# A change to a kernel

A Trainium2 kernel in raw Bass. Each change is traced through the code before it is run; then its result is given, and at the end why.

## The inputs

From the reference program:

~~~python
D_MODEL = 1024
BATCH = 1
SEQ = 512
DEPTH = 2
DEC_BATCH = 8
DEC_SEQ = 16
PAST_LEN = 128
CHUNK = 64
N_EVEN = (DEPTH + 1) // 2
N_ODD = DEPTH // 2
N_HEADS = 8
N_KV_HEADS = 2
Q_PER_KV = N_HEADS // N_KV_HEADS
HEAD_DIM = 64
ATTN_WIDTH = N_HEADS * HEAD_DIM
KV_WIDTH = N_KV_HEADS * HEAD_DIM
WINDOW = 128
WINDOW_CHUNKS = WINDOW // CHUNK
N_BUCKETS = 32
MAX_DISTANCE = 128
CONV_WIDTH = D_MODEL // 2
CONV_K = 3
IN_WIDTH = ATTN_WIDTH + 2 * KV_WIDTH + 3 * CONV_WIDTH
MIX_WIDTH = ATTN_WIDTH + CONV_WIDTH
SPLIT_POINTS = (ATTN_WIDTH, ATTN_WIDTH + KV_WIDTH, ATTN_WIDTH + 2 * KV_WIDTH,
                ATTN_WIDTH + 2 * KV_WIDTH + CONV_WIDTH, ATTN_WIDTH + 2 * KV_WIDTH + 2 * CONV_WIDTH)
POOL_SIZES = (2, 4, 8, 16)
POOL_GROUPS = len(POOL_SIZES)
POOL_GROUP = D_MODEL // POOL_GROUPS
POOL_MAX = max(POOL_SIZES)
D_FF = 2816
EPS = 1e-6
NEG = -1e30
kernel_name = "hybrid_streaming_encoder_step"
_drawn_inputs = setup_inputs
def setup_inputs(seed: int = 0) -> dict:
    key = jax.random.key(seed)
    ks = jax.random.split(key, 20)
    f32 = jnp.float32
    def nrm(k, shape, s):
        return s * jax.random.normal(k, shape, f32)
    lc = min(WINDOW, PAST_LEN)
    return {
        "x_prompt": nrm(ks[0], (BATCH, SEQ, D_MODEL), 1.0),
        "x_sample": nrm(ks[1], (DEC_BATCH, DEC_SEQ, D_MODEL), 1.0),
        "cache_attn_k": nrm(ks[2], (N_EVEN, DEC_BATCH, lc, N_KV_HEADS, HEAD_DIM), 1.0),
        "cache_attn_v": nrm(ks[3], (N_EVEN, DEC_BATCH, lc, N_KV_HEADS, HEAD_DIM), 1.0),
        "cache_conv": nrm(ks[4], (N_EVEN, DEC_BATCH, CONV_K - 1, CONV_WIDTH), 1.0),
        "cache_pool": nrm(ks[5], (N_ODD, DEC_BATCH, POOL_MAX - 1, D_MODEL), 1.0),
        "norm_g": 1.0 + nrm(ks[6], (DEPTH, 3, D_MODEL), 0.05),
        "ffn_w_gate": nrm(ks[7], (DEPTH, 2, D_MODEL, D_FF), D_MODEL ** -0.5),
        "ffn_w_up": nrm(ks[8], (DEPTH, 2, D_MODEL, D_FF), D_MODEL ** -0.5),
        "ffn_w_down": nrm(ks[9], (DEPTH, 2, D_FF, D_MODEL), D_FF ** -0.5),
        "mix_w_in": nrm(ks[10], (N_EVEN, D_MODEL, IN_WIDTH), D_MODEL ** -0.5),
        "mix_w_out": nrm(ks[11], (N_EVEN, MIX_WIDTH, D_MODEL), MIX_WIDTH ** -0.5),
        "conv_w": nrm(ks[12], (N_EVEN, CONV_K, CONV_WIDTH), CONV_K ** -0.5),
        "attn_sinks": nrm(ks[13], (N_EVEN, N_HEADS), 0.5),
        "rel_bias_table": nrm(ks[14], (N_BUCKETS, N_HEADS), 0.5),
        "pool_w": nrm(ks[15], (N_ODD, POOL_GROUPS, POOL_GROUP, POOL_GROUP), POOL_GROUP ** -0.5),
        "pool_scale": 1.0 + nrm(ks[16], (N_ODD, D_MODEL), 0.1),
        "final_norm_g": 1.0 + nrm(ks[17], (D_MODEL,), 0.05),
    }
def setup_inputs(seed=0):
    import zlib
    import numpy as np
    out = dict(_drawn_inputs(seed))
    spreads = {}
    factors = {'attn_sinks': 35.656, 'rel_bias_table': 2.917}
    for name, (base, spread) in spreads.items():
        noise = np.random.default_rng([zlib.crc32(name.encode()), seed]).standard_normal(out[name].shape)
        drawn = base * np.exp(spread * noise) if base else spread * noise
        out[name] = __import__('jax').numpy.asarray(drawn.astype(out[name].dtype))
    for name, factor in factors.items():
        out[name] = (out[name] * factor).astype(out[name].dtype)
    return out
~~~

## The kernel

This version passes the check below. Parts that the changes do not touch are left out, as marked.

~~~python
from contextlib import ExitStack
import numpy as np
import concourse.bass as bass
from concourse import mybir
F32 = mybir.dt.float32
F32R = mybir.dt.float32r
ACT = mybir.ActivationFunctionType
ALU = mybir.AluOpType
AX = mybir.AxisListType
P = 128
D_MODEL, D_FF = 1024, 2816
SEQ, STREAMS, T_NEW = 512, 8, 16
TOKENS = SEQ + STREAMS * T_NEW
HALF = TOKENS // 2
KT = D_MODEL // P
# ... lines 16 to 34 left out
NORM = {"ffn0": 0, "mix": 1, "ffn1": 2, "ffn2": 3, "pool": 4, "ffn3": 5, "end": 6}
SPLIT_NORM = {0: 0, 1: 1, 2: 2, 3: 3, 5: 4}
ROWS_NORM = {4: 0, 6: 1}
AFTER = {"ffn0": "mix", "mix": "ffn1", "ffn1": "ffn2", "ffn2": "pool", "pool": "ffn3", "ffn3": "end"}
V_SCALE, V_CONV, V_ROWS = 56, 64, 76
MIX_CHUNKS = [("kv", 0), ("q", 0), ("q", 1), ("conv", 0), ("conv", 1), ("conv", 2), ("conv", 3), ("gate", 0), ("gate", 1)]
PAIRED = [(a, h) for i in range(4) for h in (0, 1) for a in (2 * i, 2 * i + 1)]
HALVES = [(a, h) for h in (0, 1) for a in range(8)]
MIX_UNITS = [(0, 0), (0, 1)] + [(2 * i + 1 + a, h) for i in range(4) for h in (0, 1) for a in (0, 1)]
ATTN_UNITS = NCHUNK + STREAMS // 2
ROW_TURNS = [(0, 0, P), (1, 0, P), (2, 0, P // 2), (2, P // 2, P), (3, 0, P), (4, 0, P)]
ATTN_FROM = 3
def first_half_count(m):
    return 8 if m in (0, 5) else 14
def first_k(phase):
    return 8 if phase == "mix" else GROUPS[0]
# ... lines 51 to 61 stand in the diff
            body(i)
    if peel_last:
        body(n - 1)
def bucket_one_hot():
    out = np.zeros((NBUCKETS, LINE), np.float32)
    for i in range(LINE - 1):
        rel = i - 191
        n = abs(rel)
        if n < 8:
            b = n
        else:
            b = 8
# ... lines 74 to 88 left out
def build(nc, ins, outs):
# ... lines 90 to 95 left out
    with ExitStack() as stack:
# ... lines 97 to 108 left out
        x = sbuf("x", [P, KT, TOKENS])
        xg_hi = sbuf("xg_hi", [P, KT, TOKENS], F32R)
        xg_lo = sbuf("xg_lo", [P, KT, TOKENS], F32R)
# ... lines 112 to 122 left out
        vec = sbuf("vec", [P, V_ROWS])
# ... lines 124 to 158 left out
        XG_HI, XG_LO = OUT_HI + 16384 + 20480, OUT_HI + 16384 + 2 * 20480
        bands = over("bands", [P, KT, TOKENS], XG_HI)
        xg = over("xg", [P, KT, TOKENS], XG_LO)
# ... lines 162 to 173 left out
        gate_scaled, silu_done, hidden_done, hidden_hi, hidden_lo = (
            sem("gate_scaled"), sem("silu_done"), sem("hidden_done"), sem("hidden_hi"), sem("hidden_lo"))
        out_mm, x_updated = sem("out_mm"), sem("x_updated")
# ... lines 177 to 195 left out
        xg_done, row_sums_mm, row_rms_done, row_rstd_done = sem("xg_done"), sem("row_sums_mm"), sem("row_rms_done"), sem("row_rstd_done")
        rows_turned, rows_left, rows_right = sem("rows_turned"), sem("rows_left"), sem("rows_right")
        kv_stored, conv_stored, rows_stored = sem("kv_stored"), sem("conv_stored"), sem("rows_stored")
        def cols(half, lo=0, hi=HALF):
            return slice(half * HALF + lo, half * HALF + hi)
        def turn_bank(i):
            return (4, 5, 2, 3)[i % 4] if i < KT else 4 + i % 2
# ... lines 203 to 226 left out
        def _(sp):
# ... lines 228 to 276 left out
            def load_ffn(phase, layer, which, next_in, next_out):
                for g in range(3):
                    f0 = sum(GROUPS[:g]) + 2
                    n_in = GROUPS[g] // 2 - (g == 2)
                    steps(sp, n_in, lambda i: load_ffn_in(phase, layer, which, f0 + 2 * i))
                    if g == 2:
                        next_in()
                    steps(sp, 3, lambda i: load_ffn_out(phase, layer, which, g, 2 + 2 * i))
# ... lines 285 to 333 left out
        def _(pe):
# ... lines 335 to 337 left out
                return pe.matmul(dst, w_lo, v_hi, start=False, stop=last)
            def norm_mean(m, half):
                wait(pe, ss_done, 16 * m + (16 if half else first_half_count(m)))
                pe.matmul(psum[:, 6 + half, 0:HALF], mean_w[:], ss[:, half], start=True, stop=True).then_inc(mean_mm, 1)
            def row_sums(r, part):
                m = NORM[("pool", "end")[r]]
                wait(pe, ss_done, 16 * m + (16 if part else 14))
                tokens = [(0, 0, P), (1, 0, P), (2, 0, P // 2)] if part == 0 else [(2, 0, P), (3, 0, P), (4, 0, P)]
                for tile, lo, hi in tokens:
                    last = pe.matmul(psum[lo:hi, sums_bank(r, part), tile:tile + 1],
                                     ss[:].rearrange("p a t -> p (a t)")[:, tile * P + lo:tile * P + hi],
                                     mean_w[:, 0:1], start=True, stop=True)
# ... lines 350 to 362 stand in the diff
            def turn_x(i):
                half, d = i // 8, i % 8
                wait(pe, x_ready, i - (3 if i < KT else 1))
                at = 0
                for tile, lo, hi in (((0, 0, 128), (1, 0, 128), (2, 0, 64)), ((2, 64, 128), (3, 0, 128), (4, 0, 128)))[half]:
                    last = pe.transpose(psum[:, turn_bank(i), at:at + hi - lo], x_nat[lo:hi, tile, d * P:d * P + P], ident[lo:hi, lo:hi])
                    at += hi - lo
                last.then_inc(x_turned, 1)
            def turns_between(j):
                def between(t, k):
                    if j == 0 and t == 0 and k + 4 < KT:
                        turn_x(k + 4)
                    if j == 0 and k == 0:
                        pe.wait_ge(in_split, t + 1)
                    if j == 0 and t == 0:
                        pe.wait_ge(xg_lo_done, k + 1)
                    if j == 0 and (t, k) == (1, 0):
                        norm_mean(0, 0)
                        pe.wait_ge(start_landed[3], 16)
                        pe.wait_ge(start_landed[4], 16)
                    if t != j and k % 2 == 0:
                        turn_x(8 + 4 * j + k // 2)
                return between
            def in_unit(phase, n, slot, j, u, half, between=None):
                if isinstance(u, int) and u == 0:
                    pass
                else:
                    wait(pe, in_split, 2 * n + 2)
                wait(pe, in_read, u - 1)
                for t in range(2):
                    for k in range(8):
                        if between:
                            between(t, k)
                        last = product(psum[:, 2 * j + t, 0:HALF], in_hi[:, slot, t, k], in_lo[:, slot, t, k],
                                       xg_hi[:, k, cols(half)], xg_lo[:, k, cols(half)], k == 0, k == 7)
# ... lines 398 to 409 stand in the diff
            def ffn(phase, index):
                m = NORM[phase]
                for g, gk in enumerate(GROUPS):
                    f0 = sum(GROUPS[:g])
                    def in_body(i, peeled):
                        n = IN_CHUNK[phase] + f0 + 2 * i
                        u = IN_UNIT[phase] + 2 * f0 + 4 * i
                        for q, (j, half) in enumerate(((0, 0), (1, 0), (0, 1), (1, 1))):
                            if peeled and g == 0 and j == 0 and (index, half) != (0, 0):
                                xg_ready(m, half)
                                norm_mean(m, half)
                            if peeled and index == 3 and q == 1:
                                pe.wait_ge(x_updated, OUT_UNIT["ffn3"])
                            in_unit(phase, n + j, (IN_CHUNK[phase] + j) % 2, q % 2, u + q, half,
# ... lines 424 to 445 stand in the diff
            pe.wait_ge(const_landed, 32)
            pe.matmul(psum[0:8, 6, 0:LINE], table[:, :], one_hot[:, :], start=True, stop=True).then_inc(line_mm, 1)
            for tile in (0, 1, 2):
                pe.wait_ge(start_landed[tile], 16)
            for i in range(4):
                turn_x(i)
            pe.wait_ge(dve_ready, 1)
            pe.wait_ge(line_ready, 1)
            ffn("ffn0", 0)
            def scores(t):
                wait(pe, scores_biased, t)
                wait(pe, attn_lo, t - 1)
# ... lines 458 to 517 left out
            for step, (c, half) in enumerate(MIX_UNITS):
                n = IN_CHUNK["mix"] + c
                if step in (0, 1):
                    xg_ready(NORM["mix"], half)
                    norm_mean(NORM["mix"], half)
# ... lines 523 to 562 left out
            for p, (d, half) in enumerate(PAIRED):
# ... lines 564 to 566 left out
                out_unit("mix", OUT_CHUNK["mix"] + d, d, 8, OUT_UNIT["mix"] + p, half, None)
            ffn("ffn1", 1)
            ffn("ffn2", 2)
            def band(i):
                half, d = i // KT, i % KT
# ... lines 572 to 576 left out
                if i == 2:
                    pe.wait_ge(x_updated, OUT_UNIT["pool"])
                if i == KT:
# ... lines 580 to 584 left out
                own, first, spill = (bands[:, 2 * g, HALF + lo:HALF + hi] for lo, hi in ((0, P), (P, 2 * P), (2 * P, 2 * P + HIST)))
# ... lines 586 to 592 left out
                for q, (rows, matrix, at) in enumerate(parts):
                    last = pe.matmul(dst[:, at:at + matrix.shape[1]], rows, matrix, start=(q == 0), stop=(q == 4))
                last.then_inc(band_mm, 1)
            def pool_product(p):
                half, d = p // KT, p % KT
# ... lines 598 to 600 left out
                wait(pe, x_updated, OUT_UNIT["pool"] + p - 1)
                pe.wait_ge(band_lo, KT * half + 2 * g + 2)
                for k in range(2):
                    block_at = (g * 2 + k) * 2 + d % 2
                    last = product(psum[:, 2 + p % 2, 0:HALF], in_hi[:, n % 2, block_at // 8, block_at % 8],
                                   in_lo[:, n % 2, block_at // 8, block_at % 8],
                                   a_hi[:, g * 2 + k, cols(half)], a_lo[:, g * 2 + k, cols(half)], k == 0, k == 1)
                last.then_inc(out_mm, 1)
            for i in range(2 * KT + 3):
                if i == 3:
                    row_sums(0, 1)
                if i in (4, 5, 6):
                    turn_rows(0, i - 1)
                if i < 2 * KT:
                    band(i)
# ... lines 616 to 624 stand in the diff
                act.wait_ge(mean_mm, 2 * SPLIT_NORM[m] + half + 1)
                act.activation(rstd[:, half], psum[:, 6 + half, 0:HALF], ACT.Sqrt, bias=eps[:, 0:1]).then_inc(rms_done, 1)
            def row_rms(r, part):
                act.wait_ge(row_sums_mm, 2 * r + part + 1)
                bank = sums_bank(r, part)
                for rows, c in row_stats(part):
                    last = act.activation(row_rstd[rows, c], psum[rows, bank, c], ACT.Sqrt, bias=eps[rows, 0:1])
                last.then_inc(row_rms_done, 1)
            def rows_out(r, i):
                tile, lo, hi = ROW_TURNS[i]
                act.wait_ge(rows_turned, 6 * r + i + 1)
                act.wait_ge(row_rstd_done, 2 * r + (1 if i < 3 else 2))
                act.activation((h_rows, y_nat)[r][lo:hi, tile, 0:512], psum[lo:hi, 2 * rows_pair(r, i)], ACT.Copy,
                               scale=row_rstd[lo:hi, tile:tile + 1]).then_inc(rows_left, 1)
# ... lines 639 to 649 left out
            def toward_norm(m, p, d, half, v):
                act.wait_ge(x_updated, v + 1)
                wait(act, ss_done, 16 * m + p - 1)
                act.activation(sq(p % 2), x[:, d, cols(half)], ACT.Square).then_inc(sq_done, 1)
                if m in SPLIT_NORM:
                    act.activation(xg_hi[:, d, cols(half)], x[:, d, cols(half)], ACT.Copy,
                                   scale=vec[:, bass.ds(8 * m + d, 1)]).then_inc(xg_hi_done, 1)
            def start_tile(i):
                half, d = i // 8, i % 8
                act.wait_ge(x_turned, i + 1)
                act.activation(x[:, d, cols(half)], psum[:, turn_bank(i), 0:HALF], ACT.Copy).then_inc(x_ready, 1)
                act.wait_ge(x_ready, i + 1)
                act.activation(xg_hi[:, d, cols(half)], x[:, d, cols(half)], ACT.Copy, scale=vec[:, d:d + 1]).then_inc(xg_hi_done, 1)
            def ffn(phase, index):
                after = AFTER[phase]
                for g, gk in enumerate(GROUPS):
                    f0 = sum(GROUPS[:g])
                    end = phase == "ffn3" and g == 2
# ... lines 668 to 674 stand in the diff
                            act.wait_ge(hidden_done, u + q + 1)
                            act.activation(a_hi[:, 2 * i + q % 2, cols(q // 2)], t2[:, q % 2], ACT.Copy).then_inc(hidden_hi, 1)
                            if peeled and index == 0 and q == 1:
                                out_hi_split(0, 16, GROUPS[0], 0)
                                out_hi_split(1, 16, GROUPS[0], 0)
                            if q >= 2 and split:
                                j = q - 2
                                in_hi_split((IN_CHUNK[phase] + j) % 2, (IN_CHUNK[phase] + f0 + 2 + j) // 2 + i,
                                            IN_UNIT[phase] + 2 * f0 + 4 * i + q + 1,
                                            index > 0 or (g == 2 and isinstance(i, int) and j == 1))
                    if g == 0:
                        in_body(0, peeled=True)
                        with act.Fori(1, gk // 2) as i:
                            in_body(i)
                    elif end:
                        steps(act, gk // 2 - 1, in_body)
                        in_body(gk // 2 - 1, False)
                    else:
                        steps(act, gk // 2, in_body, peel_last=(index == 0 and g == 2))
                    landed0, per = OUT_LANDED[phase]
                    rows = ROWS_NORM.get(NORM[after]) if g == 2 else None
                    def out_body(i):
                        v = OUT_UNIT[phase] + 16 * g + 4 * i
                        for q in range(4):
                            if rows is not None and isinstance(i, int) and i == 3 and q == 3:
                                act.wait_ge(*((conv_stored, 16 * 2), (rows_stored, 16 * 9))[rows])
                                row_rms(rows, 0)
                                for turn in range(3):
                                    rows_out(rows, turn)
                            if q >= 2:
                                j = q - 2
                                if isinstance(i, int) and i == 3 and g == 2 and after in ("mix", "end"):
                                    pass
                                elif isinstance(i, int) and i == 3 and g == 2:
                                    nxt = "ffn3" if after == "pool" else after
                                    out_hi_split(j, OUT_LANDED[nxt][0] + OUT_LANDED[nxt][1], first_k(nxt), v + q + 1)
                                else:
                                    k = gk if not (isinstance(i, int) and i == 3) else GROUPS[g + 1]
                                    out_hi_split(j, landed0 + per * (4 * g + i + 2), k, v + q + 1)
                            if g == 2:
                                toward_norm(NORM[after], 4 * i + q, 2 * i + q % 2, q // 2, v + q)
                    steps(act, 4, out_body, peel_last=g != 1)
            act.dma_start(vec_nat[0:48, :], norm_g.rearrange("l n (k c) -> (l n k) c", c=P)).then_inc(vec_landed, 16)
            act.dma_start(vec_nat[48:56, :], final_g.rearrange("(k c) -> k c", c=P)).then_inc(vec_landed, 16)
            act.dma_start(vec_nat[56:64, :], pool_scale[0].rearrange("(k c) -> k c", c=P)).then_inc(vec_landed, 16)
            act.dma_start(vec_nat[64:76, :], conv_w[0].rearrange("w (k c) -> (w k) c", c=P)).then_inc(vec_landed, 16)
            act.wait_ge(vec_turned, 1)
            act.activation(vec[:, :], psum[:, 7, 0:V_ROWS], ACT.Copy).then_inc(vec_ready, 1)
            act.wait_ge(vec_ready, 1)
            act.wait_ge(line_mm, 1)
            act.activation(line[:, :], psum[0:8, 6, 0:LINE], ACT.Copy).then_inc(line_ready, 1)
            start_tile(0)
            act.wait_ge(in_landed[0], 32)
            in_hi_tile(0, 0)
# ... lines 729 to 740 stand in the diff
                if t < NCHUNK:
                    n = min(t + 1, 3) * CHUNK + 1
                    for kv in range(2):
                        for pair in range(2):
                            q = 2 * kv + pair
                            act.activation(probs[:, kv, pair, 0:n], probs[:, kv, pair, 0:n], ACT.Exp,
                                           bias=stats[:, 0, q:q + 1], accum_out=stats[:, 1, q:q + 1]).then_inc(exp_done, 1)
                else:
                    n = PAST + T_NEW + 1
                    for i in range(2):
                        act.activation(probs[:, 0, i, 0:n], probs[:, 0, i, 0:n], ACT.Exp,
# ... lines 752 to 776 left out
            for step, (c, half) in enumerate(MIX_UNITS):
# ... lines 778 to 780 left out
                if step in (0, 1):
                    rms(NORM["mix"], half)
                if kind == "conv":
                    act.wait_ge(u_done, conv + 1)
                    for dst, src in conv_views(j, half, 0):
                        last = act.activation(dst, src, ACT.Copy, scale=vec[:, V_CONV + j:V_CONV + j + 1])
                    last.then_inc(tap0_done, 1)
                    conv += 1
                if kind == "gate":
                    if branch == 0:
                        act.wait_ge(kv_stored, 16 * 4)
                    for t in range(2):
                        act.wait_ge(branch_done, branch + 1)
                        act.activation(a_hi[:, 4 + 2 * j + t, cols(half)], t2[:, t], ACT.Copy).then_inc(branch_hi, 1)
# ... lines 795 to 824 left out
            for p, (d, half) in enumerate(PAIRED):
# ... lines 826 to 831 left out
                toward_norm(NORM["ffn1"], p, d, half, OUT_UNIT["mix"] + p)
            ffn("ffn1", 1)
            ffn("ffn2", 2)
            for i in range(2 * KT + 4):
                if i < 2 * KT:
                    act.wait_ge(band_mm, i + 1)
                    act.activation(a_hi[:, i % KT, cols(i // KT)], psum[:, 4 + (i + 2) % 4, 0:HALF], ACT.Copy).then_inc(band_hi, 1)
# ... lines 839 to 842 left out
                if i >= 4:
                    toward_norm(NORM["ffn3"], i - 4, (i - 4) % KT, (i - 4) // KT, OUT_UNIT["pool"] + i - 4)
# ... lines 845 to 847 left out
            ffn("ffn3", 3)
            row_rms(1, 1)
            for turn in (3, 4, 5):
                rows_out(1, turn)
        @block.vector
        def _(dve):
            def in_lo_tile(slot, t, split):
                wait(dve, in_hi_done, split + t + 1)
                dve.tensor_tensor(in_lo[:, slot, t], in_raw[:, slot, t], in_hi[:, slot, t].bitcast(F32), ALU.subtract).then_inc(in_split, 1)
            def in_lo_split(slot, split):
                in_lo_tile(slot, 0, split)
                in_lo_tile(slot, 1, split)
            def out_lo_split(slot, c, k):
# ... lines 861 to 872 stand in the diff
                    dve.scalar_tensor_tensor(xg_lo[:, d, cols(half)], x[:, d, cols(half)], vec[:, bass.ds(8 * m + d, 1)],
                                             xg_hi[:, d, cols(half)].bitcast(F32), ALU.mult, ALU.subtract).then_inc(xg_lo_done, 1)
            def update_x(v, d, half, bank, scale):
                wait(dve, out_mm, v + 1)
                dve.scalar_tensor_tensor(x[:, d, cols(half)], psum[:, bank, 0:HALF], scale, x[:, d, cols(half)],
                                         ALU.mult, ALU.add).then_inc(x_updated, 1)
            def norm_factor(m, half):
                dve.wait_ge(rms_done, 2 * SPLIT_NORM[m] + half + 1)
                dve.reciprocal(rstd[:, half], rstd[:, half]).then_inc(rstd_done, 1)
                dve.memset(ss[:, half], 0.0).then_inc(ss_cleared, 1)
                dve.wait_ge(rstd_done, 2 * SPLIT_NORM[m] + half + 1)
            def row_factor(r, part):
                dve.wait_ge(row_rms_done, 2 * r + part + 1)
                for rows, c in row_stats(part):
                    last = dve.reciprocal(row_rstd[rows, c], row_rstd[rows, c])
                last.then_inc(row_rstd_done, 1)
                dve.wait_ge(row_rstd_done, 2 * r + part + 1)
            def rows_out(r, i):
                tile, lo, hi = ROW_TURNS[i]
                dve.wait_ge(rows_turned, 6 * r + i + 1)
                dve.tensor_scalar((h_rows, y_nat)[r][lo:hi, tile, 512:1024], psum[lo:hi, 2 * rows_pair(r, i) + 1],
                                  row_rstd[lo:hi, tile:tile + 1], None, ALU.mult).then_inc(rows_right, 1)
            def ffn(phase, index):
                m, after = NORM[phase], AFTER[phase]
                if index > 0:
                    dve.wait_ge(ss_done, 16 * m + 16)
                for g, gk in enumerate(GROUPS):
                    f0 = sum(GROUPS[:g])
                    def in_body(i, peeled=False, split=True):
                        u = 44 * index + 2 * f0 + 4 * i
# ... lines 903 to 909 stand in the diff
                            dve.tensor_tensor(t1[:, b], psum[:, 2 * b, 0:HALF], rstd[:, half], ALU.mult).then_inc(gate_scaled, 1)
                            wait(dve, hidden_lo, u + q - 1)
                            dve.tensor_tensor(t2[:, b], psum[:, 2 * b + 1, 0:HALF], rstd[:, half], ALU.mult).then_inc(in_read, 1)
                            wait(dve, silu_done, u + q + 1)
                            wait(dve, in_read, unit + q + 1)
                            dve.tensor_tensor(t2[:, b], t2[:, b], t1[:, b], ALU.mult).then_inc(hidden_done, 1)
                            wait(dve, hidden_hi, u + q + 1)
                            dve.tensor_tensor(a_lo[:, 2 * i + b, cols(half)], t2[:, b],
                                              a_hi[:, 2 * i + b, cols(half)].bitcast(F32), ALU.subtract).then_inc(hidden_lo, 1)
                            if peeled and index == 0 and q == 1:
                                out_lo_split(0, 0, GROUPS[0])
                                out_lo_split(1, 1, GROUPS[0])
                            if half and split:
                                in_lo_split((IN_CHUNK[phase] + b) % 2, 2 * (IN_CHUNK[phase] + f0 + 2 * i + 2 + b))
                    if g == 0:
                        if index == 0:
                            dve.wait_ge(line_stored, 16)
                        in_body(0, peeled=True)
                        with dve.Fori(1, gk // 2) as i:
                            in_body(i)
                    elif phase == "ffn3" and g == 2:
                        steps(dve, gk // 2 - 1, in_body)
                        in_body(gk // 2 - 1, split=False)
                    else:
                        steps(dve, gk // 2, in_body)
                    rows = ROWS_NORM.get(NORM[after]) if g == 2 else None
                    def out_body(i):
                        v = OUT_UNIT[phase] + 16 * g + 4 * i
                        for q in range(4):
                            half, b = q // 2, q % 2
                            if rows is not None and isinstance(i, int) and i == 3 and q == 3:
                                dve.wait_ge(*((conv_stored, 16 * 2), (rows_stored, 16 * 9))[rows])
                                row_factor(rows, 0)
                                for turn in range(3):
                                    rows_out(rows, turn)
                            update_x(v + q, 2 * i + b, half, 4 + b, 0.5)
                            if half:
                                last = isinstance(i, int) and i == 3
                                if last and g == 2:
                                    if after not in ("mix", "end"):
                                        nxt = "ffn3" if after == "pool" else after
                                        out_lo_split(b, OUT_CHUNK[nxt] + b, first_k(nxt))
                                else:
                                    out_lo_split(b, OUT_CHUNK[phase] + 8 * g + 2 * i + 2 + b, GROUPS[g + 1] if last else gk)
                            if g == 2:
                                toward_norm(NORM[after], 4 * i + q, 2 * i + b, half)
                    steps(dve, 4, out_body, peel_last=g != 1)
            dve.memset(mean_w[:], 1.0 / D_MODEL)
            dve.memset(eps[:], EPS)
            dve.memset(ss[:, 0], 0.0).then_inc(ss_cleared, 1)
            dve.memset(ss[:, 1], 0.0).then_inc(ss_cleared, 1)
            dve.memset(stats[:], 0.0).then_inc(dve_ready, 1)
            dve.wait_ge(vec_ready, 1)
            toward_norm(0, 0, 0, 0)
            in_lo_tile(0, 0, 0)
# ... lines 965 to 976 stand in the diff
            def bias_scores(t):
                dve.wait_ge(scores_mm, t + 1)
                n = keys(t)
                if t < NCHUNK:
                    dve.tensor_copy(probs[:, :, :, 0:1], sink_p[:])
                    for kv in range(2):
                        last = dve.scalar_tensor_tensor(probs[:, kv, :, 1:1 + n],
                                                        psum[:, 4 + kv, 0:384].rearrange("p (a k) -> p a k", a=2)[:, :, 0:n], SCALE,
                                                        bias_p[:, kv, :, WINDOW + CHUNK - n:], ALU.mult, ALU.add)
                    rows = probs[:, :, :, 0:1 + n]
                    negmax, width = stats[:, 0, 0:4].rearrange("p (a b) -> p a b", a=2), 4
                else:
                    for i in range(2):
                        dve.tensor_copy(probs[:, 0, i, 0:1], sink_s[:])
                    for i in range(2):
                        last = dve.scalar_tensor_tensor(probs[:, 0, i, 1:1 + n], psum[:, 4, 192 * i:192 * i + n], SCALE,
                                                        bias_s[:, :], ALU.mult, ALU.add)
                    rows = probs[:, 0, :, 0:1 + n]
# ... lines 995 to 997 left out
                dve.tensor_reduce(negmax, rows, AX.X, ALU.max).then_inc(max_found, 1)
                dve.wait_ge(max_found, t + 1)
                dve.tensor_scalar(stats[:, 0, 0:width], stats[:, 0, 0:width], -1.0, None, ALU.mult).then_inc(max_done, 1)
# ... lines 1001 to 1003 left out
                for q in range(width):
                    row = probs[:, q // 2, q % 2, 1:1 + n]
                    last = dve.tensor_scalar(row, row, stats[:, 2, q:q + 1], None, ALU.mult)
                last.then_inc(probs_done, 1)
            def attn_out(t):
                dve.wait_ge(attn_hi, t + 1)
                dst, src = attn_views(t, a_lo)
                hi, _ = attn_views(t, a_hi)
                dve.tensor_tensor(dst, src, hi.bitcast(F32), ALU.subtract).then_inc(attn_lo, 1)
# ... lines 1013 to 1018 left out
            dve.wait_ge(ss_done, 16 * NORM["mix"] + 16)
            conv = tails = branch = 0
            for step, (c, half) in enumerate(MIX_UNITS):
# ... lines 1022 to 1026 left out
                if step in (0, 1):
                    norm_factor(NORM["mix"], half)
                dve.wait_ge(in_mm, unit + 1)
                if kind in ("kv", "q"):
                    for t in range(2):
                        if kind == "kv":
                            parts = [((k_t, v_t)[t][:, cols(half)], 0, HALF, 1)]
# ... lines 1034 to 1040 left out
                        for dst, lo, hi, n_parts in parts:
                            src, r = psum[:, bank + t, lo:hi], rstd[:, half, lo:hi]
                            if n_parts > 1:
                                src, r = (z.rearrange("p (a b) -> p a b", a=n_parts) for z in (src, r))
                            last = dve.tensor_tensor(dst, src, r, ALU.mult)
                    last.then_inc(in_read, 1)
                if kind == "conv":
# ... lines 1048 to 1050 left out
                    dve.tensor_tensor(t1[:, 0], psum[:, bank, 0:HALF], rstd[:, half], ALU.mult)
                    dve.tensor_tensor(t2[:, 0], psum[:, bank + 1, 0:HALF], rstd[:, half], ALU.mult).then_inc(in_read, 1)
                    dve.wait_ge(in_read, unit + 1)
                    wait(dve, tail_kept, tails)
                    if half == 0:
                        dve.tensor_tensor(u_p[:, j % 2, 2:2 + HALF], t1[:, 0], t2[:, 0], ALU.mult).then_inc(u_done, 1)
                    else:
# ... lines 1058 to 1060 left out
                        dve.tensor_tensor(u_p[:, j % 2, 2 + HALF:], t1[:, 0, 0:w], t2[:, 0, 0:w], ALU.mult)
                        dve.tensor_tensor(u_s[:, j % 2, :, 2:], t1[:, 0, w:].rearrange("p (s t) -> p s t", s=STREAMS),
                                          t2[:, 0, w:].rearrange("p (s t) -> p s t", s=STREAMS), ALU.mult).then_inc(u_done, 1)
                    conv += 1
                    dve.wait_ge(tap0_done, conv)
                    for tap, done in ((1, tap1_done), (2, conv_done)):
                        if tap == 2:
                            dve.wait_ge(tap1_done, conv)
                        for dst, src in conv_views(j, half, tap):
                            row = V_CONV + CONV_T * tap + j
                            last = dve.scalar_tensor_tensor(dst, src, vec[:, row:row + 1], dst, ALU.mult, ALU.add)
# ... lines 1072 to 1077 left out
                if kind == "gate":
                    wait(dve, branch_lo, branch)
                    dve.wait_ge(u_done, 8)
                    for t in range(2):
                        last = dve.tensor_tensor(t2[:, t], psum[:, bank + t, 0:HALF], rstd[:, half], ALU.mult)
# ... lines 1083 to 1085 left out
                    for t in range(2):
                        dve.tensor_tensor(t2[:, t], t2[:, t], conv_y[:, 2 * j + t, cols(half)], ALU.mult).then_inc(branch_done, 1)
                    for t in range(2):
                        dve.wait_ge(branch_hi, branch + t + 1)
                        dve.tensor_tensor(a_lo[:, 4 + 2 * j + t, cols(half)], t2[:, t],
                                          a_hi[:, 4 + 2 * j + t, cols(half)].bitcast(F32), ALU.subtract).then_inc(branch_lo, 1)
# ... lines 1092 to 1104 left out
            for p, (d, half) in enumerate(PAIRED):
# ... lines 1106 to 1108 left out
                toward_norm(NORM["ffn1"], p, d, half)
            ffn("ffn1", 1)
            ffn("ffn2", 2)
            for i in range(2 * KT + 5):
                if i < 2 * KT:
                    c = cols(i // KT)
                    dve.wait_ge(band_hi, i + 1)
                    dve.tensor_tensor(a_lo[:, i % KT, c], psum[:, 4 + (i + 2) % 4, 0:HALF], a_hi[:, i % KT, c].bitcast(F32),
# ... lines 1117 to 1122 left out
                if 4 <= i < 2 * KT + 4:
                    d = (i - 4) % KT
                    update_x(OUT_UNIT["pool"] + i - 4, d, (i - 4) // KT, 2 + i % 2, vec[:, V_SCALE + d:V_SCALE + d + 1])
                if i >= 5:
                    toward_norm(NORM["ffn3"], i - 5, (i - 5) % KT, (i - 5) // KT)
# ... lines 1128 to 1130 left out
            for turn in (3, 4, 5):
                rows_out(1, turn)
        @block.gpsimd
        def _(pool):
# ... lines 1135 to 1140 left out
            for i in range(16):
                wait(pool, x_ready, i + 1)
                wait(pool, ss_done, i - 1)
                pool.tensor_tensor(sq_start[:, i % 2], x[:, i % 8, cols(i // 8)], x[:, i % 8, cols(i // 8)], ALU.mult).then_inc(sq_done, 1)
# ... lines 1145 to 1148 left out
            for h in range(8):
                kv, pair, g = h // 4, h // 2 % 2, h % 2
                pool.dma_start(bias_s[h * T_NEW:(h + 1) * T_NEW, :],
                               bass.AP(line_dram.tensor, h * CHUNK * LINE + CHUNK - 1, [[LINE - 1, T_NEW], [1, PAST + T_NEW]])).then_inc(bias_landed, 16)
                pool.dma_start(sink_s[h * T_NEW:(h + 1) * T_NEW, :],
                               bass.AP(sinks.tensor, h, [[0, T_NEW], [1, 1]])).then_inc(bias_landed, 16)
                pool.dma_start(sink_p[g * 64:g * 64 + 64, kv, pair, :],
                               bass.AP(sinks.tensor, h, [[0, CHUNK], [1, 1]])).then_inc(bias_landed, 16)
# ... lines 1157 to 1160 left out
            for h in range(8):
                kv, pair, g = h // 4, h // 2 % 2, h % 2
                pool.dma_start(bias_p[g * 64:g * 64 + 64, kv, pair, :],
                               bass.AP(line_dram.tensor, h * CHUNK * LINE + CHUNK - 1, [[LINE - 1, CHUNK], [1, WINDOW + CHUNK]])).then_inc(bias_landed, 16)
# ... lines 1165 to 1202 left out
~~~

## The check

Each version is built for the chip and then run in the instruction-level simulator with its race detector on. The run must end, and the outputs must be finite and agree with the reference within bounds. A version can fail by a data race, a semaphore race, a deadlock, NaN or inf, wrong values, a read of memory that it has not written, or a refusal by the build. The simulator fills memory that was never written with NaN and refuses most reads of bytes that still belong to an earlier tile. The race detector takes semaphore waits and drains, with what follows from them, as order. Queue order serves between TensorE's matmuls and transposes, except in the row-tile case below; on another engine it does not order a compute instruction's write after an earlier compute instruction's read, whatever the distance. It also counts as data races, when nothing orders them, two engines on one PSUM bank and 32-partition quadrant, reads included; two matmuls from different row tiles of one tiling mode into one bank and quadrant; and two Pool instructions in which different Q7 cores both read or both write the same 16 partitions, the cores being counted from each operand's start partition. A wait on an engine's compute instruction covers its earlier compute instructions. Most reads of SBUF or PSUM bytes last written under another tensor's name are refused, padding included.

## Change 1, to the kernel above

~~~diff
--- before.py
+++ after.py
@@ -51,11 +51,21 @@
 def wait(eng, sem, value):
     if not isinstance(value, int) or value > 0:
         eng.wait_ge(sem, value)
-def steps(eng, n, body, peel_first=False, peel_last=False):
+def steps(eng, n, body, peel_first=False, peel_last=False, pairs=False):
     lo, hi = int(peel_first), n - int(peel_last)
     if peel_first:
         body(0)
-    if hi - lo == 1:
+    if pairs and (hi - lo) % 2:
+        body(lo)
+        lo += 1
+    if pairs and hi - lo == 2:
+        body(lo)
+        body(lo + 1)
+    elif pairs and hi > lo:
+        with eng.Fori(lo, hi, 2) as i:
+            body(i)
+            body(i + 1)
+    elif hi - lo == 1:
         body(lo)
     elif hi > lo:
         with eng.Fori(lo, hi) as i:
@@ -350,13 +360,15 @@
                 last.then_inc(row_sums_mm, 1)
             def turn_rows(r, i):
                 tile, _, hi = ROW_TURNS[i]
-                wait(pe, xg_done, 16 * r + (14 if i < 3 else 16))
+                wait(pe, xg_done, 16 * r + (14 if i < 3 else 15))
                 if r == 0 and i == 3:
                     pe.wait_ge(row_rms_done, 2)
                 before = i if r == 0 and i >= 3 else i - 1
                 wait(pe, rows_left, 6 * r + before)
                 wait(pe, rows_right, 6 * r + before)
                 for d in range(KT):
+                    if i == 3 and d == KT - 1:
+                        pe.wait_ge(xg_done, 16 * (r + 1))
                     last = pe.transpose(psum[0:hi, 2 * rows_pair(r, i) + d // 4, (d % 4) * P:(d % 4 + 1) * P],
                                         xg[:, d, tile * P:tile * P + hi], ident[:, :])
                 last.then_inc(rows_turned, 1)
@@ -398,12 +410,13 @@
                 last.then_inc(in_mm, 1)
             def xg_ready(m, half):
                 wait(pe, xg_lo_done, 16 * SPLIT_NORM[m] + (16 if half else first_half_count(m)))
-            def out_unit(phase, c, d, group_k, v, half, ready):
+            def out_unit(phase, c, d, group_k, v, half, ready, between=lambda k: None):
                 wait(pe, out_split, c + 1)
                 wait(pe, x_updated, v - 1)
                 if ready is not None:
                     pe.wait_ge(*ready)
                 for k in range(group_k):
+                    between(k)
                     last = product(psum[:, 4 + d % 2, 0:HALF], out_hi[:, d % 2, k], out_lo[:, d % 2, k],
                                    a_hi[:, k, cols(half)], a_lo[:, k, cols(half)], k == 0, k == group_k - 1)
                 last.then_inc(out_mm, 1)
@@ -424,22 +437,24 @@
                                     turns_between(j) if peeled and index == 0 and not half else None)
                     if g == 0:
                         in_body(0, True)
-                        with pe.Fori(1, gk // 2) as i:
+                        for i in range(1, gk // 2):
                             in_body(i, False)
                     else:
-                        steps(pe, gk // 2, lambda i: in_body(i, False))
+                        steps(pe, gk // 2, lambda i: in_body(i, False), pairs=True)
                     hidden = 44 * index + 2 * (f0 + gk)
                     def out_body(i):
                         c = OUT_CHUNK[phase] + 8 * g + 2 * i
                         v = OUT_UNIT[phase] + 16 * g + 4 * i
                         for q, (j, half) in enumerate(((0, 0), (1, 0), (0, 1), (1, 1))):
-                            if rows is not None and isinstance(i, int) and i == 3 and q == 3:
+                            turning = rows is not None and isinstance(i, int) and i == 3 and q == 3
+                            if turning:
                                 row_sums(rows, 0)
-                                for turn in range(3):
-                                    turn_rows(rows, turn)
-                            out_unit(phase, c + j, j, gk, v + q, half, (hidden_lo, hidden - 2 + 2 * half) if j == 0 else None)
+                                turn_rows(rows, 0)
+                                turn_rows(rows, 1)
+                            out_unit(phase, c + j, j, gk, v + q, half, (hidden_lo, hidden - 2 + 2 * half) if j == 0 else None,
+                                     lambda k: turn_rows(rows, 2) if turning and k == 6 else None)
                     rows = ROWS_NORM.get(NORM[AFTER[phase]]) if g == 2 else None
-                    steps(pe, 4, out_body, peel_first=(index == 0 and g == 0), peel_last=rows is not None)
+                    steps(pe, 4, out_body, peel_first=(index == 0 and g == 0), peel_last=rows is not None, pairs=True)
             pe.wait_ge(pool_ready, 1)
             pe.wait_ge(vec_landed, 16 * 4)
             pe.transpose(psum[:, 7, 0:V_ROWS], vec_nat[:, :], ident[0:V_ROWS, 0:V_ROWS]).then_inc(vec_turned, 1)
@@ -616,9 +631,10 @@
                 if i >= 3:
                     pool_product(i - 3)
             ffn("ffn3", 3)
+            turn_rows(1, 3)
             row_sums(1, 1)
-            for turn in (3, 4, 5):
-                turn_rows(1, turn)
+            turn_rows(1, 4)
+            turn_rows(1, 5)
         @block.scalar
         def _(act):
             def rms(m, half):
@@ -668,7 +684,7 @@
                     def in_body(i, split=True, peeled=False):
                         u = 44 * index + 2 * f0 + 4 * i
                         for q in range(4):
-                            if peeled and q in (0, 2):
+                            if peeled and q in (0, 2) and (index, q) != (0, 0):
                                 rms(NORM[phase], q // 2)
                             act.wait_ge(gate_scaled, u + q + 1)
                             act.activation(t1[:, q % 2], t1[:, q % 2], ACT.Silu).then_inc(silu_done, 1)
@@ -729,12 +745,13 @@
             for i in range(1, 8):
                 start_tile(i)
             in_hi_tile(0, 1)
-            start_tile(8)
-            start_tile(9)
             in_hi_split(1, 0, 0, False)
-            for i in range(10, 16):
+            for i in range(8, 12):
                 start_tile(i)
             act.wait_ge(dve_ready, 1)
+            rms(0, 0)
+            for i in range(12, 16):
+                start_tile(i)
             ffn("ffn0", 0)
             def exps(t):
                 act.wait_ge(max_done, t + 1)
@@ -861,12 +878,12 @@
                 wait(dve, out_hi_done, c + 1)
                 dve.tensor_tensor(out_lo[:, slot, 0:k], out_raw[:, slot, 0:k], out_hi[:, slot, 0:k].bitcast(F32), ALU.subtract).then_inc(out_split, 1)
             def toward_norm(m, p, d, half):
+                if m in ROWS_NORM:
+                    dve.tensor_scalar(xg[:, d, cols(half)], x[:, d, cols(half)], vec[:, bass.ds(8 * m + d, 1)], None, ALU.mult).then_inc(xg_done, 1)
                 wait(dve, sq_done, 16 * m + p + 1)
                 wait(dve, ss_done, 16 * m + p)
                 dve.wait_ge(ss_cleared, 2 * m + 2)
                 dve.tensor_tensor(ss[:, half], ss[:, half], sq_start[:, p % 2] if m == 0 else sq(p % 2), ALU.add).then_inc(ss_done, 1)
-                if m in ROWS_NORM:
-                    dve.tensor_scalar(xg[:, d, cols(half)], x[:, d, cols(half)], vec[:, bass.ds(8 * m + d, 1)], None, ALU.mult).then_inc(xg_done, 1)
                 if m in SPLIT_NORM:
                     sm = SPLIT_NORM[m]
                     wait(dve, xg_hi_done, 16 * sm + p + 1)
@@ -903,7 +920,7 @@
                         unit = IN_UNIT[phase] + 2 * f0 + 4 * i
                         for q in range(4):
                             half, b = q // 2, q % 2
-                            if peeled and q in (0, 2):
+                            if peeled and q in (0, 2) and (index, q) != (0, 0):
                                 norm_factor(m, half)
                             wait(dve, in_mm, unit + q + 1)
                             wait(dve, hidden_done, u + q - 1)
@@ -965,12 +982,12 @@
             for i in range(1, 8):
                 toward_norm(0, i, i, 0)
             in_lo_tile(0, 1, 0)
-            toward_norm(0, 8, 0, 1)
-            toward_norm(0, 9, 1, 1)
             in_lo_split(1, 2)
-            toward_norm(0, 10, 2, 1)
-            for p in range(11, 16):
-                toward_norm(0, p, p % 8, 1)
+            for i in range(8, 12):
+                toward_norm(0, i, i - 8, 1)
+            norm_factor(0, 0)
+            for i in range(12, 16):
+                toward_norm(0, i, i - 8, 1)
             ffn("ffn0", 0)
             def keys(t):
                 return min(t + 1, 3) * CHUNK if t < NCHUNK else PAST + T_NEW
~~~

### Trace

1. The hunks, in order.
 - `steps`: gains `pairs`, two trips per loop body.
 - `turn_rows`: first wait on `xg_done` for `i >= 3` is 15 instead of 16, and turn 3 waits 16*(r+1) at `d == KT - 1`.
 - `out_unit`: a `between(k)` hook.
 - PE `ffn`: group 0 unrolled, the others with `pairs`; row turn 2 moved into the last out unit at `k == 6`.
 - PE tail: `turn_rows(1, 3)` before `row_sums(1, 1)`.
 - ACT: `rms(0, 0)` moved out of `in_body` to the start, tiles reordered.
 - DVE `toward_norm`: the `xg` write moved above three waits.
 - DVE: `norm_factor(0, 0)` moved out of `in_body` into the start.

2. `steps` with `pairs`. With n=4 and no peel: lo=0, hi=4, difference 4, `Fori(0, 4, 2)` does i=0,1 then 2,3. With n=4 and `peel_last`: range 0..3, odd, so `body(0)`, then difference 2 gives `body(1)`, `body(2)`, and finally `body(3)` as an int, which the `i == 3` test needs. With `peel_first`: `body(0)`, then lo=1, hi=4, `body(1)`, `body(2)`, `body(3)`. Each trip is issued once, in order. With n=3: `body(0)`, `body(1)`, `body(2)`. Trip counts are unchanged.

3. Does `k == 6` ever occur? `GROUPS` is on an unseen line, but `first_k` returns `8 if phase == "mix" else GROUPS[0]`, which only makes sense if GROUPS[0] is not 8. 2816/128 is 22 chunks over three groups, and `a_hi` has 8 k slots in use, so (6, 8, 8) fits. The last group then has k=0..7, and turn 2 is issued at k=6. It raises `rows_turned` to 6r+3, which ACT and DVE `rows_out(r, 2)` need.

 A circular wait? Turn 2 waits `rows_left` and `rows_right` at 6r+1, both produced by `rows_out(r, 0)`, which needs turn 0 and `row_rms`/`row_factor` part 0. Both come before the unit with q=3 on PE. `row_sums(rows, 0)` waits ss_done 16m+14; p=13 is (d=7, half 0), which needs out units up to q=1 only. No cycle is visible. The accumulating group is in bank 5; the pair bank `2 * rows_pair` is on unseen lines.

4. `turn_rows` at 15. DVE issues p=14 for (6, half 1) and p=15 for (7, half 1). Count 15 covers d=0..6 of half 1, and d=7 waits 16*(r+1). For pool r=0 this is 16, for r=1 it is 32. Every block read has its write counted. The inner test `i == 3` applies to both r; turns 4 and 5 follow on the same queue. This order holds.

5. The start. ACT now does tiles 8..11, then `rms(0, 0)`, which waits mean_mm 1. PE issues `norm_mean(0, 0)` at `(t, k) == (1, 0)` of unit 0, waiting ss_done 8. Those eight come from DVE p=0..7, before the moved code. `turn_x(8..11)` are issued at j=0, t=1, k=0,2,4,6, and `turn_x(8)` follows `norm_mean` in the same callback. ACT tiles 8..11 therefore find their turns. `rms` then finds mean_mm, and tiles 12..15 are turned in unit 1, t=0, k=0..6; unit 1 waits `in_split` 4, met by `in_lo_split(1, 2)` before the tiles. `turn_x(12)` waits x_ready 11, which tile 10 gives. No deadlock.

6. DVE side: after p=11, `norm_factor(0, 0)` waits rms_done 1, computes rstd half 0, clears `ss[:, 0]` and waits rstd_done 1. The memset follows PE's read through mean_mm then rms_done. p=12..15 touch `ss[:, 1]` only. `in_body` skips the pair for `(0, 0)` on both ACT and DVE, so counts are kept: q=2 still expects rms_done 2. `eps` is written before `dve_ready`, which ACT waits on before `rms`.

7. `toward_norm` for `ROWS_NORM`, m=4 and m=6. New order:
 `dve.tensor_scalar(xg[:, d, cols(half)], x[:, d, cols(half)], ...)`, then `wait(dve, sq_done, ...)`.
 Who wrote `x[:, d, cols(half)]`? In `out_body`, `update_x(v + q, 2 * i + b, half, 4 + b, 0.5)`, a DVE instruction writing that slice with `.then_inc(x_updated, 1)`. Its wait, on `out_mm`, comes before its own write.
 Question: does something on DVE wait for that write before the `xg` read?

8. Follow ffn2, g=2, i=0, q=0. `half` is 0, so the `out_lo_split` branch is skipped. Then `toward_norm(4, 0, 0, 0)` has `xg` as its first instruction, directly behind `update_x` for d=0, half 0. Between them stands no wait at all. In the old order `sq_done` >= 16m+1 stood first; the ACT square behind it waits `x_updated, v + 1`, so the write was ordered through ACT and back.

9. The other trips. For q=2, half 1, `out_lo_split` stands between, whose printed wait is `out_hi_done`. ACT's matching `out_hi_split` takes v+q+1, the count of `out_mm` units, and nothing there shows a wait for this x update. For i=3, q=3 the row factor work precedes `update_x`, so it cannot cover it either. The q=1 trip is as bare as q=0. So several of the 16 slices, at least those of half 0, have no ordering; the same holds for m=6 in ffn3.

10. Is queue order on DVE enough? The Trainium skill's VectorE page says the pipeline flush is not a data-visibility fence and that a same-engine read after write with no semaphore was measured to read stale data at the tail of a tile just written. The two operations here are back to back over the same 320 columns. The kernel's own style agrees: `norm_factor` ends in `dve.wait_ge(rstd_done, ...)`, `max_found` is waited after the reduce, `in_read` before t2 is reread.

11. `xg` written earlier against its readers: the region underlies `xg_lo`, last read by PE in the in units of the phase; the `out_mm` wait of `update_x` covers those by PE order. That side closes; only the read of `x` remains open.

12. Weighing: the start reorder, the pairing and the moved turns hold on the printed lines. The unordered `x` read on DVE happens on every schedule in ffn2's third group, since no wait exists there. A value error might or might not show, but the detector should name the pair first. The forecast is a data race between `update_x` and the `xg` `tensor_scalar`.

Verdict before the run: it fails with a data race (chance of passing: 6 in 100).

### Result

The version failed with a data race.

~~~text
RaceCondition: Single-core race (core 0)
READ(x) without proper synchronization with prior op WRITE(x) which is DVE instruction #1282, but this READ is only synchronized with DVE instructions through #1278.
Prior Instruction I-17675 : DVE TensorScalarPtr out=[dt.float32@x_set:R[DVE_tmp_17673][[5120, 128], [1, 320]]] in=[dt.float32@psum_set+2048:[[4096, 128], [1, 320]], 0.5, dt.float32@x_set:R[DVE_tmp_17673][[5120, 128], [1, 320]]] op0=AluOpType.mult reverse0=False op1=AluOpType.add reverse1=False apply_transpose=False is_tensor_scalar_addr=False is_scalar_tensor_tensor=True is_tensor_tensor_scan=False negate_second_output=False  update:S[x_updated]++1
Current Instruction I-17678 : DVE TensorScalarPtr out=[dt.float32@xg_79_set:R[DVE_tmp_17676][[5120, 128], [1, 320]]] in=[dt.float32@x_set:R[DVE_tmp_17673][[5120, 128], [1, 320]], dt.float32@vec_set:R[DVE_tmp_17683][[76, 128], [1, 1]]] op0=AluOpType.mult reverse0=False op1=AluOpType.bypass reverse1=False apply_transpose=False is_tensor_scalar_addr=False is_scalar_tensor_tensor=False is_tensor_tensor_scan=False negate_second_output=False  update:S[xg_done]++1
~~~

## Trying a fix

Steps 7 and 8 of the trace found it: write I-17675 is `update_x`, DVE #1282, while `xg` read I-17678 is ordered only through #1278. The repair tried here supplies a wait on `x_updated` between them. At the call in `out_body`, `v + q + 1` is the count and serves both m=4 and m=6.

~~~diff
--- before.py
+++ after.py
@@ -970,4 +970,6 @@
                                     out_lo_split(b, OUT_CHUNK[phase] + 8 * g + 2 * i + 2 + b, GROUPS[g + 1] if last else gk)
                             if g == 2:
+                                if rows is not None:
+                                    dve.wait_ge(x_updated, v + q + 1)
                                 toward_norm(NORM[after], 4 * i + q, 2 * i + b, half)
                     steps(dve, 4, out_body, peel_last=g != 1)
~~~

The wait counts exactly the update just issued, so each `xg` read follows its write, in ffn2 and ffn3 alike; ACT already waits the same count. DVE raises it alone, so no cycle arises, and it also orders successive `xg_done` increments, which the new 15 needs. The `xg` write still precedes `sq_done`. What remains is a second fault hidden on unseen lines, such as the banks of the moved row turns. Chance of passing: 85 in 100.

The patched version passed the check.

The patch cures the fault: the `xg` read now waits for the update it uses, for m=4 and m=6 alike. It gives up only back-to-back issue of that pair; `xg` still precedes `sq_done`. The phrase "which the new 15 needs" is false: before the sixteenth `xg` write, `row_factor` already waits `row_rstd_done`, which covers the fifteenth. The patched version was not run on a chip, and no run tested the other hunks alone.

## Why change 1 failed

The rule comes from the check and the message: issue order on DVE does not make a read see an earlier write, a wait does. Before the change `sq_done` gave that order, since ACT's `Square` follows `act.wait_ge(x_updated, v + 1)`.

On a chip, the VectorE page says the DRAIN does not make this order safe; it measured stale tails. This pair is not run, so harm there is possible but unsettled.

The trace in hindsight. The forecast before the first run was right. Steps 7, 8 and 10 decided it, and they hold. The message does not print the phase; `psum_set+2048` is bank 4, which with the register offset fits a looped trip, likely q=0.

Step 3 guesses GROUPS as (6, 8, 8) and leaves the `rows_pair` bank to left-out lines; step 9 rests on the left-out body of `out_hi_split`. Step 12 therefore says too much where it has the moved turns hold on the printed lines. The pass of the patched version accepts, for the simulator, the start reorder, the pairing and the moved turns together.

To carry over. When an instruction is moved above a wait, trace what that wait ordered through another engine: on DVE, a read of what an earlier DVE instruction wrote needs a wait or a drain that covers that write, directly or through another engine.
